# A change to a kernel

A Trainium2 kernel in raw Bass. Each change is traced through the code before it is run; then its result is given, and at the end why.

## The inputs

From the reference program:

~~~python
D_MODEL = 1024
BATCH = 1
SEQ = 1024
DEPTH = 1
CHUNK = 64
RET_HEADS = 8
RET_DQK = 64
RET_DV = 128
SB_HEADS = 8
SB_DH = 64
SB_BLOCK = 128
D_FF = 4 * D_MODEL
ROPE_BASE = 10000.0
EPS = 1e-6
RET_QK = RET_HEADS * RET_DQK
RET_V = RET_HEADS * RET_DV
SB_W = SB_HEADS * SB_DH
IN_SPLITS = (RET_QK, RET_QK, RET_V, RET_V, SB_W, SB_W, SB_W, D_MODEL, D_MODEL)
D_IN = 2 * RET_QK + 2 * RET_V + 3 * SB_W + 2 * D_MODEL
kernel_name = "hybrid_retention_stickbreaking_block"
_drawn_inputs = setup_inputs
def setup_inputs(seed: int = 0) -> dict:
    key = jax.random.key(seed)
    ks = jax.random.split(key, 18)
    nrm = jax.random.normal
    f32 = jnp.float32
    x = nrm(ks[0], (BATCH, SEQ, D_MODEL), f32)
    c = nrm(ks[1], (BATCH, D_MODEL), f32)
    offset = jax.random.randint(ks[2], (BATCH, 1), 0, 256, dtype=jnp.int32) * CHUNK
    positions = (offset + jnp.arange(SEQ, dtype=jnp.int32)[None, :]).astype(jnp.int32)
    ada_w = nrm(ks[3], (DEPTH, D_MODEL, 6 * D_MODEL), f32) * D_MODEL ** -0.5
    ada_b = 0.01 * nrm(ks[4], (DEPTH, 6 * D_MODEL), f32)
    pre_mix_g = 1.0 + 0.02 * nrm(ks[5], (DEPTH, D_MODEL), f32)
    post_mix_g = 1.0 + 0.02 * nrm(ks[6], (DEPTH, D_MODEL), f32)
    pre_ffn_g = 1.0 + 0.02 * nrm(ks[7], (DEPTH, D_MODEL), f32)
    post_ffn_g = 1.0 + 0.02 * nrm(ks[8], (DEPTH, D_MODEL), f32)
    w_in = nrm(ks[9], (DEPTH, D_MODEL, D_IN), f32) * D_MODEL ** -0.5
    ret_gn_g = 1.0 + 0.02 * nrm(ks[10], (DEPTH, RET_V), f32)
    w_ret_branch = nrm(ks[11], (DEPTH, RET_V, D_MODEL), f32) * RET_V ** -0.5
    w_sb_branch = nrm(ks[12], (DEPTH, SB_W, D_MODEL), f32) * SB_W ** -0.5
    w_out = nrm(ks[13], (DEPTH, D_MODEL, D_MODEL), f32) * D_MODEL ** -0.5
    w_ff1 = nrm(ks[14], (DEPTH, D_MODEL, D_FF), f32) * D_MODEL ** -0.5
    w_ff2 = nrm(ks[15], (DEPTH, D_FF, D_MODEL), f32) * D_FF ** -0.5
    return {"x": x, "c": c, "positions": positions, "ada_w": ada_w, "ada_b": ada_b,
            "pre_mix_g": pre_mix_g, "post_mix_g": post_mix_g, "pre_ffn_g": pre_ffn_g,
            "post_ffn_g": post_ffn_g, "w_in": w_in, "ret_gn_g": ret_gn_g,
            "w_ret_branch": w_ret_branch, "w_sb_branch": w_sb_branch, "w_out": w_out,
            "w_ff1": w_ff1, "w_ff2": w_ff2}
def setup_inputs(seed=0):
    import zlib
    import numpy as np
    out = dict(_drawn_inputs(seed))
    spreads = {}
    factors = {'ada_b': 3.199,
     'pre_mix_g': 3.441,
     'post_mix_g': 4.805,
     'pre_ffn_g': 53.121,
     'post_ffn_g': 81.11,
     'ret_gn_g': 60.729}
    for name, (base, spread) in spreads.items():
        noise = np.random.default_rng([zlib.crc32(name.encode()), seed]).standard_normal(out[name].shape)
        drawn = base * np.exp(spread * noise) if base else spread * noise
        out[name] = __import__('jax').numpy.asarray(drawn.astype(out[name].dtype))
    for name, factor in factors.items():
        out[name] = (out[name] * factor).astype(out[name].dtype)
    return out
~~~

## The kernel

This version passes the check below. Parts that the changes do not touch are left out, as marked.

~~~python
import math
from contextlib import ExitStack
import numpy as np
import concourse.bass as bass
from concourse import mybir
P = 128
D = 1024
S = 1024
T = S // P
KC = D // P
HALF = 512
CHUNK = 64
# ... lines 13 to 16 left out
PIECE = 2048
RAW = PIECE // 2
STICK_G, STICK_TILES = 2, 16
# ... lines 20 to 25 left out
PC_STICK = 0
PC_GATE = PC_STICK + 3 * STICK_G
PC_RET = PC_GATE + 3 * GATE_G
# ... lines 29 to 32 left out
TL_STICK = 1
TL_GATE = TL_STICK + STICK_G * STICK_TILES
# ... lines 35 to 47 left out
ADA_V = 8
# ... lines 49 to 71 left out
STICK_BESIDE = {
    0: ((2, 0, 8), (3, 0, 8)), 1: ((4, 0, 8), (5, 0, 8)), 2: ((6, 0, 8),), 3: ((7, 0, 8), (8, 0, 8)), 4: ((9, 0, 8),),
    5: ((10, 0, 4),), 6: ((10, 4, 8),), 7: ((11, 0, 8),), 8: ((12, 0, 4),), 9: ((12, 4, 8),), 10: ((13, 0, 8),),
    12: ((14, 0, 5),), 13: ((14, 5, 8), (15, 0, 3)), 14: ((15, 3, 8),), 15: ((16, 0, 4),), 16: ((16, 4, 8),), 17: ((17, 0, 4),),
    18: ((17, 4, 8),), 19: ((18, 0, 8),), 20: ((19, 0, 8),), 21: ((20, 0, 8),), 22: ((21, 0, 8),),
    24: ((22, 0, 5),), 25: ((22, 5, 8), (23, 0, 3)), 26: ((23, 3, 8),), 27: ((24, 0, 8),), 28: ((25, 0, 8),), 29: ((26, 0, 4),),
    30: ((26, 4, 8),), 31: ((27, 0, 8),), 32: ((28, 0, 4),), 33: ((28, 4, 8),), 34: ((29, 0, 8),),
# ... lines 79 to 85 stand in the diff
P1, P4, P6, P5, P7, P3, P2 = range(7)
P_FSLOT = (0, 1, 2, 0, 1, 2, 0)
P_WSLOT = (0, 1, 2, 3, 0, 1, 2)
H_ORDER = ((0, 0), (0, 1), (1, 0), (1, 1), (2, 0), (2, 1), (3, 1), (3, 0))
H_TOKENS = tuple((c, th) for th in range(2) for c in range(4))
# ... lines 91 to 95 left out
class Steps:
    def __init__(self, eng, sem):
        self.eng, self.sem, self.n, self.add = eng, sem, 0, None
    def __call__(self, instruction):
        self.n += 1
        instruction.then_inc(self.sem, 1)
        self.eng.wait_ge(self.sem, self.n if self.add is None else self.add + self.n)
    def enter(self, it, per):
        self.add, self.first, self.per = it * per, self.n, per
    def leave(self, turns):
        assert self.n - self.first == self.per, (self.n - self.first, self.per)
        self.n, self.add = self.first + turns * self.per, None
def build_block(nc, x, wstream, ada, ada_rows, smalls, pos, ident, maskd, dprime, adab, postg, out, m1_dram, mods, x2_dram):
# ... lines 109 to 112 left out
    with ctx:
        def sem(name):
            return ctx.enter_context(nc.semaphore(name))
        def sb(name, shape, dt, c=ctx):
            return c.enter_context(nc.sbuf_tensor(name, shape, dt))
        w_hi = sb("w_hi", [P, 2, PIECE], f32r)
        w_lo = sb("w_lo", [P, 2, PIECE], f32r)
        raw = sb("raw", [P, 2, RAW], f32)
        id_f = sb("id_f", [P, P], f32)
        sm = sb("sm", [P, C_END], f32)
        scale2 = sb("scale2", [P, KC], f32)
        shift2 = sb("shift2", [P, KC], f32)
        silu_c = sb("silu_c", [P, KC], f32)
        tiny = sb("tiny", [P, 96], f32)
        ones = sb("ones", [P, 1], f32)
# ... lines 128 to 133 left out
        with ExitStack() as c:
            ada_s = sb("ada_s", [P, 2 * ADA_V, D], f32, c)
        with ExitStack() as c:
            hid = sb("hid", [P, 4, S], f32, c)
            w2 = sb("w2", [P, 4, RAW], f32, c)
# ... lines 139 to 146 left out
        with ExitStack() as c:
# ... lines 148 to 152 left out
            pos_i = sb("pos_i", [P, T], i32, c)
            pos_f = sb("pos_f", [P, T], f32, c)
            msk_f = sb("msk_f", [P, P], f32, c)
# ... lines 156 to 158 left out
        with ExitStack() as c:
# ... lines 160 to 166 left out
            sg = sb("sg", [P, 2, 2, HALF], f32, c)
            uu = sb("uu", [P, 2, 2, HALF + 8], f32, c)
            id_b = sb("id_b", [P, P], bf16, c)
            msk_b = sb("msk_b", [P, P], bf16, c)
            ada_r = sb("ada_r", [P, ADA_RING, RAW], f32, c)
# ... lines 172 to 198 left out
        w_hi4, w_lo4 = (w[:, :, :].rearrange("p a (b n) -> p (a b) n", b=2) for w in (w_hi, w_lo))
# ... lines 200 to 209 left out
        ps = ctx.enter_context(nc.psum_tensor("ps", [P, 8, HALF], f32))
        pg = ps[:, 0:4, :]
        px = ps[:, 4:8, :]
        o_banks = ps[:, 3:5, 0:RET_DV]
        s_banks = ps[:, 5:7, 0:P]
        kv_bank = ps[:, 7, 0:2 * RET_DV]
        def chunk_bank(u):
            return ps[:, 2 + u % 6 if u < 8 else 4 + (u - 8) % 3, :]
        def x_slot(i):
            return xs[:, (i + 4) % T, :]
        def ada_bank(v, hv):
            return px[0:1, (0, 2, 0, 0)[v] + hv, :]
        def qk_bank(t):
            return ps[:, (6, 7, 0, 1, 2, 3, 6, 7)[t], 0:256]
        def tile_bank(n):
# ... lines 225 to 231 stand in the diff
        gemm_done = sem("gemm_done")
        ev_act, ev_dve = sem("ev_act"), sem("ev_dve")
        ada_sum, n1_sc = sem("ada_sum"), sem("n1_sc")
        ada_acc, ada_row_in = sem("ada_acc"), [sem(f"ada_row_in{n}") for n in range(ADA_RING)]
        ada_mm, ada_ev, mods_out = sem("ada_mm"), sem("ada_ev"), sem("mods_out")
        act_own, dve_own = sem("act_own"), sem("dve_own")
        ang_ready, trig_done = sem("ang_ready"), sem("trig_done")
        n1_root, n1_x, n1_tr, n1_split = sem("n1_root"), sem("n1_x"), sem("n1_tr"), sem("n1_split")
        ada_in = [sem(f"ada_in{n}") for n in range(ADA_V + 1)]
        qk_low, ada_half = sem("qk_low"), sem("ada_half")
        z_done, sg_done, scan_done, a_done = sem("z_done"), sem("sg_done"), sem("scan_done"), sem("a_done")
        at_tr, at_ready, av_done = sem("at_tr"), sem("at_ready"), sem("av_done")
        sbt_ready, sbt_split, pad_set = sem("sbt_ready"), sem("sbt_split"), sem("pad_set")
        m1_out, m1_in, cols_in, cols_ready = sem("m1_out"), sem("m1_in"), sem("cols_in"), sem("cols_ready")
        dp_in, rot_done, qk_tr, qkT_ready = [sem("dp_in0"), sem("dp_in1")], sem("rot_done"), sem("qk_tr"), sem("qkT_ready")
        kdec_done, s_done, st_ready, kv_done = sem("kdec_done"), sem("s_done"), sem("st_ready"), sem("kv_done")
        state_done, o_done, o_copied = sem("state_done"), sem("o_done"), sem("o_copied")
        rvar_ready, rroot_done, rnorm_done = sem("rvar_ready"), sem("rroot_done"), sem("rnorm_done")
        sig_done, r_tr, r_gated, r_hi_done, r_lo_done = (
            sem("sig_done"), sem("r_tr"), sem("r_gated"), sem("r_hi_done"), sem("r_lo_done"))
        gl_mm, mix_hi, mix_lo = sem("gl_mm"), sem("mix_hi"), sem("mix_lo")
        rows_in, gtg_ready, x_in = sem("rows_in"), sem("gtg_ready"), [sem("x_in_lo"), sem("x_in_hi"), sem("x_in_last")]
        y_root, x2_root, x2_ready, x2_out, n2_x, n2_tr, n2_sc, n2_split = (
            sem("y_root"), sem("x2_root"), sem("x2_ready"), sem("x2_out"), sem("n2_x"), sem("n2_tr"), sem("n2_sc"), sem("n2_split"))
        ff_sq, ff_hi, ff_lo, ff_s = sem("ff_sq"), sem("ff_hi"), sem("ff_lo"), sem("ff_s")
        w2_in, ff_whi, ff_wlo, ff_t, ff_ev = [sem(f"w2_in{b}") for b in range(4)], sem("ff_whi"), sem("ff_wlo"), sem("ff_t"), sem("ff_ev")
        fin_root, fin_x2 = sem("fin_root"), sem("fin_x2")
        fin_ready, out_done, rows2_in = sem("fin_ready"), sem("out_done"), sem("rows2_in")
        gtg2_ready = sem("gtg2_ready")
        block = ctx.enter_context(nc.Block())
        @block.sync
        def _(sp):
            def load(src, slot, after):
                if after is not None:
                    sp.wait_ge(*after)
                sp.dma_start(raw[:, slot, :], src).then_inc(raw_full[slot], 16)
            xv = x.rearrange("(t p) d -> p t d", p=P)
            def x_load(n, lo, hi):
# ... lines 270 to 275 stand in the diff
            x_load(1, 2, 4)
            for n in range(ADA_V - 1):
                ada_load(n, 2 * n, 2 * n + 2)
            for n in range(ADA_V - 1, ADA_V + 1):
                ada_load(n, n + 7, n + 8)
            def piece_in(n):
                for h in range(2):
                    load(wstream[2 * n + h, :, :], h, (w_split, 4 * n + 2 * h - 2))
            def ada_rows_in(lo, hi):
                for m in range(lo, hi):
                    if m >= ADA_RING:
                        sp.wait_ge(ada_acc, m - ADA_RING + 1)
                    sp.dma_start(ada_r[:, m % ADA_RING, :], ada_rows[m, :, :]).then_inc(ada_row_in[m % ADA_RING], 16)
# ... lines 289 to 291 left out
            for n in range(2, PC_GATE + 3):
                piece_in(n)
            ada_rows_in(0, 6)
            piece_in(PC_GATE + 3)
            ada_rows_in(6, 12)
            piece_in(PC_GATE + 4)
            ada_rows_in(12, 19)
            piece_in(PC_GATE + 5)
            ada_rows_in(19, 26)
            piece_in(PC_GATE + 6)
            ada_rows_in(26, 32)
            with sp.Fori(PC_GATE + 7, PC_FF) as n:
# ... lines 304 to 308 left out
            def ff_second(g, b, after):
                sp.wait_ge(*after)
                sp.dma_start(w2[:, b, :], unit(g, 4 + b)).then_inc(w2_in[b], 16)
# ... lines 312 to 315 left out
            sp.wait_ge(gemm_done, TL_FF)
            sp.dma_start(xb[:, 3, :], x.rearrange("(t p) d -> p t d", p=P)[:, 7, :]).then_inc(x_in[2], 16)
            for b in range(4):
                ff_second(0, b, (gemm_done, TL_FF))
            with sp.Fori(1, FF_G) as g:
# ... lines 321 to 328 left out
            for t in range(T):
                sp.wait_ge(fin_ready, t + 1)
                sp.dma_start(ov[:, t, :], y[:, t, :]).then_inc(out_done, 16)
            sp.wait_ge(out_done, 16 * T)
        @block.gpsimd
        def _(pool):
            def piece(n, use, slot, free):
                if free is not None:
                    pool.wait_ge(gemm_done, free)
                for h in range(2):
                    part = slice(h * RAW, (h + 1) * RAW)
                    pool.wait_ge(raw_full[h], 16 * use)
                    nc.gpsimd.tensor_tensor(w_hi[:, slot, part], raw[:, h, :], zero[:, 0:1].broadcast_to([P, RAW]), ALU.add).then_inc(w_split, 1)
                    pool.wait_ge(w_split, 4 * n + 2 * h + 1)
                    nc.gpsimd.tensor_tensor(w_lo[:, slot, part], raw[:, h, :], w_hi[:, slot, part].bitcast(f32),
# ... lines 344 to 355 stand in the diff
                piece(PC_GATE + j, RAW_GATE // 2 + j + 1, j % 2, TL_GATE + free)
            with pool.Fori(0, RET_G // 2) as g:
                for j, slot, free in ((0, 0, -4), (1, 1, 0), (2, 0, 8), (3, 1, 16), (4, 0, 20), (5, 1, 28)):
                    piece(PC_RET + 6 * g + j, RAW_RET // 2 + 6 * g + j + 1, slot,
                          TL_RET + 2 * RET_TILES * g + free)
            with pool.Fori(0, MERGE_G) as g:
                for j, slot, free in ((0, 0, -4), (1, 1, 0)):
                    piece(PC_MERGE + 2 * g + j, RAW_MERGE // 2 + 2 * g + j + 1, slot,
                          TL_MERGE + MERGE_TILES * g + free)
            for j in range(5):
                piece(PC_OUT + j, RAW_OUT // 2 + j + 1, j % 2, TL_OUT + OUT_TILES * (j - 1))
            for j in range(5, OUT_G):
                for h in range(2):
                    part = slice(h * RAW, (h + 1) * RAW)
                    pool.wait_ge(out_whi, 2 * (j - 5) + h + 1)
                    nc.gpsimd.tensor_tensor(w_lo[:, j % 2, part], raw[:, h, :], w_hi[:, j % 2, part].bitcast(f32),
# ... lines 372 to 377 left out
            def ff_group(g):
# ... lines 379 to 400 left out
                for c in range(2):
                    low(g, FF_UNITS + c, c, raw[:, c, :])
                pool.wait_ge(ff_wlo, FF_UNITS * g + FF_UNITS + 2)
            for c in range(4):
                low(0, c, c, raw[:, c % 2, :])
            ff_group(0)
            with pool.Fori(1, FF_G - 1) as g:
                for c in range(2, 4):
                    low(g, c, c, raw[:, c - 2, :])
                ff_group(g)
            for c in range(2, 4):
                low(FF_G - 1, c, c, raw[:, c - 2, :])
# ... lines 413 to 417 left out
        def _(pe):
            def tile(outp, lhs, rhs, chunks, sem=gemm_done, ready=None):
# ... lines 420 to 426 left out
                last.then_inc(sem, 1)
            def piece_T(n, slot, xh, xl, free, banks=pg, chunks=KC, cols=256, order=TT, after=None):
                pe.wait_ge(w_split, 4 * n + 4)
                for j, (m, th) in enumerate(order):
                    if free(j) is not None:
                        pe.wait_ge(*free(j))
                    tile(banks[:, j % 4, :],
                         lambda k: tuple(w[:, slot, k * cols + m * P:k * cols + (m + 1) * P] for w in (w_hi, w_lo)),
# ... lines 435 to 438 left out
            def piece_N(n, slot, xh, xl, free, chunks=KC, cols=256, after=None, tiles=range(T), bank=lambda t: pg[:, t % 4, 0:256], ready=None):
                pe.wait_ge(w_split, 4 * n + 4)
                for t in tiles:
                    if free(t) is not None:
                        pe.wait_ge(*free(t))
                    tile(bank(t),
                         lambda k: (xh[:, k, t * P:(t + 1) * P], xl[:, k, t * P:(t + 1) * P]),
                         lambda k: tuple(w[:, slot, k * cols:(k + 1) * cols] for w in (w_hi, w_lo)),
                         chunks, ready=ready if t == tiles[0] else None)
# ... lines 448 to 454 stand in the diff
                if u in (0, 8):
                    pe.wait_ge(n1_x, 4 * (th + 1))
                if u in (6, 7):
                    pe.wait_ge(n1_split, 2 * (u - 5))
                if u >= 11:
                    pe.wait_ge(n1_split, 2 * (u - 2))
                for q in range(4):
                    last = nc.tensor.transpose(chunk_bank(u)[:, q * P:(q + 1) * P],
                                               x_slot(4 * th + q)[:, c * P:(c + 1) * P], id_f[:, :])
                last.then_inc(n1_tr, 1)
            def ada_columns(v, rows_, vector, start, stop):
                for c in range(KC):
                    last = nc.tensor.matmul(ps[:, 0, v * KC + c:v * KC + c + 1], rows_[:, c * P:(c + 1) * P], vector,
                                            start=(start and c == 0), stop=stop, skip_group_check=True)
                return last
            def ada_slice(n):
                v, k = divmod(n, ADA_V)
# ... lines 472 to 491 stand in the diff
                return nc.tensor.matmul(outp, lo, r_hi_, start=False, stop=stop)
            def scores(U):
                G, k = divmod(U, N_UNITS)
                i, b0, b1, diagonal = UNITS[k]
                w = (b1 - b0) * P
# ... lines 497 to 508 left out
                if diagonal:
                    for h in range(2):
                        nc.tensor.matmul(z_bank(2 * U + h, w)[:, w - P:w], id_b[:, :], msk_b[:, :], start=False, stop=True).then_inc(z_done, 1)
            def weights_transposed(U):
# ... lines 513 to 516 left out
                for h in range(2):
                    for b in range(b1 - b0):
                        last = nc.tensor.transpose(px[:, h, b * P:(b + 1) * P], sg[:, U % 2, h, b * P:(b + 1) * P], id_f[:, :])
# ... lines 520 to 538 left out
            def stick_tile(n, k0=0, k1=KC):
                kind, at, tok = STICK_TILE[n]
                piece = 3 * (at // 2) + 2 * (at % 2) if kind in "qk" else 3 * at + 1 if kind == "v" else PC_GATE
                slot = piece % 2
                if k0 == 0:
                    pe.wait_ge(w_split, 4 * piece + 4)
                    if n >= 4:
                        pe.wait_ge(*((ev_act, EA_STICK + n - 1) if STICK_TILE[n - 2][0] in "va" else (qk_low, LOW_AFTER[n - 1])))
                for k in range(k0, k1):
                    if kind == "v":
                        l, r_ = ((a[:, k, tok * P:(tok + 1) * P] for a in (a_hi, a_lo)), (w[:, slot, k * 256:(k + 1) * 256] for w in (w_hi, w_lo)))
                    else:
                        m, th = ("qk".index(kind), tok) if kind in "qk" else TT[tok]
                        l, r_ = ((w[:, slot, k * 256 + m * P:k * 256 + (m + 1) * P] for w in (w_hi, w_lo)),
# ... lines 553 to 556 left out
            def gate_tile(j):
                m, th = TT[j]
                pe.wait_ge(w_split, 4 * (PC_GATE + 1) + 4)
# ... lines 560 to 563 left out
                tile(pg[:, j, :], lambda k: tuple(w[:, 1, k * 256 + m * P:k * 256 + (m + 1) * P] for w in (w_hi, w_lo)),
# ... lines 565 to 588 left out
            def ada_row(v):
# ... lines 590 to 592 left out
                for hv in range(2):
                    last = nc.tensor.matmul(ada_bank(v, hv), ones[:, 0:1], acc[:, v, hv, :], start=True, stop=True)
                last.then_inc(ada_mm, 1)
            for g in range(GATE_G):
                ea, ev = EA_GATE + 8 * g, EV_GATE + 8 * g
                n = PC_GATE + 3 * g
# ... lines 599 to 610 left out
            def ret_group(g, sub, it):
                ea, ev = EA_RET + 8 * g, EV_RET + 12 * g
                n = PC_RET + 3 * g
                def qk_transposed(i):
# ... lines 615 to 617 left out
                    for m in range(2):
                        last = nc.tensor.transpose(px[:, i % 2, m * P:(m + 1) * P], qk[:, i, m * P:(m + 1) * P], id_f[:, :])
# ... lines 620 to 634 left out
                def g_steps(lo, hi):
                    for step in range(lo, hi):
                        (m, th), k = TT[step // KC], step % KC
                        out_ = pg[:, step // KC, :]
                        (wh, wl), (xh, xl) = ((a[:, sub, k * 256 + m * P:k * 256 + (m + 1) * P] for a in (w_hi, w_lo)),
# ... lines 640 to 673 left out
            def r_transposed(g, u):
# ... lines 675 to 678 left out
                for q in range(4):
                    last = nc.tensor.transpose(px[:, u % 2, q * P:(q + 1) * P],
                                               qk[:, 4 * th + q, h * P:(h + 1) * P], id_f[:, :])
# ... lines 682 to 693 left out
            def h2_transposed(u):
# ... lines 695 to 698 left out
                for q in range(4):
                    src = xb[:, q, c * P:(c + 1) * P] if th else x_lo[:, 2 * q + c // 4, (c % 4) * P:(c % 4 + 1) * P]
                    last = nc.tensor.transpose(px[:, u % 4, q * P:(q + 1) * P], src, id_f[:, :])
# ... lines 702 to 755 left out
            def ff_last(g):
                ev = FF_EVS * g
                ff_hidden(g, H_TOKENS)
                for n in range(16):
                    t, d = divmod(n, 2)
                    bank = ps[:, (n + 4) % 8, :]
# ... lines 762 to 783 left out
                    last.then_inc(gemm_done, 1)
            ff_group(0)
            with pe.Fori(1, FF_G - 1) as g:
                ff_group(g)
            ff_last(FF_G - 1)
# ... lines 789 to 801 stand in the diff
                own(nc.scalar.activation(sq[:, :], x_slot(i), ACT.Square, scale=D ** -0.5, accum_out=tiny[:, i:i + 1]))
            def root_x(th):
                nc.scalar.activation(tiny[:, 16 + 4 * th:20 + 4 * th], tiny[:, 4 * th:4 * th + 4], ACT.Sqrt,
                                     bias=tiny[:, 91:92]).then_inc(n1_root, 1)
            def scale_x(u):
                c = u % KC
                act.wait_ge(n1_tr, u + 1)
                nc.scalar.activation(chunk_bank(u), chunk_bank(u), ACT.Identity, bias=shift1[:, c:c + 1],
                                     scale=scale1[:, c:c + 1]).then_inc(n1_sc, 1)
# ... lines 811 to 819 stand in the diff
                if 2 <= u < 6:
                    square_x(u + 2)
            root_x(1)
            def high(n):
                kind, at, tok = STICK_TILE[n]
                bank = tile_bank(n)
                act.wait_ge(gemm_done, TL_STICK + n + 1)
                if kind == "v":
                    nc.scalar.activation(vs[:, at, tok, :, :].rearrange("p a d -> p (a d)"), bank[:, 0:256], ACT.Copy).then_inc(ev_act, 1)
                elif kind == "a":
                    m, th = TT[tok]
                    nc.scalar.activation(m1s[:, m, th * HALF:(th + 1) * HALF], bank, ACT.Sigmoid).then_inc(ev_act, 1)
# ... lines 832 to 840 stand in the diff
            for u in CHUNKS_AFTER[1]:
                scale_x(u)
            for U in range(ALL_UNITS + 3):
                if U >= 3 and (U - 3) % N_UNITS in LAST_UNIT:
                    G, k = divmod(U - 3, N_UNITS)
                    i = UNITS[k][0]
                    act.wait_ge(av_done, T * G + i + 1)
                    nc.scalar.activation(sbt_f[:, G, i * P:(i + 1) * P], px[:, 2, 0:P], ACT.Copy).then_inc(sbt_ready, 1)
                if 2 <= U < ALL_UNITS + 2:
# ... lines 850 to 852 left out
                    nc.scalar.activation(aT[:, :, 0:w], px[:, 0:2, 0:w], ACT.Copy).then_inc(at_ready, 1)
                if U < ALL_UNITS:
                    _, b0, b1, _ = UNITS[U % N_UNITS]
                    w = (b1 - b0) * P
                    for h in range(2):
                        z = z_bank(2 * U + h, w)
                        act.wait_ge(z_done, 2 * U + h + 1)
                        nc.scalar.activation(uu[:, U % 2, h, HALF - w:HALF], z, ACT.Sigmoid, scale=-1.0).then_inc(sg_done, 1)
                        nc.scalar.activation(sg[:, U % 2, h, 0:w], z, ACT.Sigmoid).then_inc(sg_done, 1)
                if late is not None:
                    piece_high(late, 1)
                    late = None
                for n, _, k1 in STICK_BESIDE.get(U, ()):
                    if k1 == KC:
                        high(n)
                        if n in SLOT_FREE:
                            piece_high(SLOT_FREE[n], 0)
# ... lines 870 to 872 left out
            def row_out(v):
                act.wait_ge(ada_mm, 1 + v + 1)
                for hv in range(2):
                    nc.scalar.activation(acc[0:1, v, hv, :], ada_bank(v, hv), ACT.Copy).then_inc(ada_ev, 1)
# ... lines 877 to 895 left out
            def ret_group(g, sub):
                act.dma_start(dp[:, sub, :, :], dprime[ds(g, 1), :, :, :].rearrange("a p h n -> (a p) h n")).then_inc(dp_in[sub], 16)
                tl = TL_RET + RET_TILES * g
                for i in range(T):
                    act.wait_ge(gemm_done, tl + 8 + i + 1)
                    nc.scalar.activation(vr[:, i, :], pg[:, i % 4, 0:256], ACT.Copy).then_inc(ev_act, 1)
                    act.wait_ge(qk_tr, 8 * g + i + 1)
                    nc.scalar.activation(qkT[:, i, :], px[:, i % 2, 0:256], ACT.Copy).then_inc(qkT_ready, 1)
                for i in range(T):
                    act.wait_ge(o_done, 8 * g + i + 1)
                    nc.scalar.activation(qk[:, i, :].rearrange("p (h n) -> p h n", h=2),
                                         o_banks, ACT.Copy).then_inc(o_copied, 1)
                act.wait_ge(rvar_ready, 2 * g + 2)
                nc.scalar.activation(tiny[:, 48:64], tiny[:, 32:48], ACT.Sqrt).then_inc(rroot_done, 1)
# ... lines 910 to 914 left out
                for u in range(4):
                    th, h = divmod(u, 2)
                    act.wait_ge(r_gated, 4 * g + u + 1)
                    nc.scalar.activation(r_hi[:, ds(2 * g + h, 1), th * HALF:(th + 1) * HALF].rearrange("p a n -> p (a n)"),
                                         wide[:, u % 2, :], ACT.Copy).then_inc(r_hi_done, 1)
# ... lines 920 to 930 left out
            for u, (c, cols) in enumerate(MIX):
                act.wait_ge(gl_mm, 2 + (12 if u < 6 else 14 if u < 8 else 16))
                nc.scalar.activation(a_hi[:, c, cols], m1[:, c, cols], ACT.Copy).then_inc(mix_hi, 1)
# ... lines 934 to 941 left out
            def root_mean_square(src, mean, root, sem, squares=scratch):
                own(nc.scalar.activation(squares, src, ACT.Square, scale=D ** -0.5, accum_out=mean))
                nc.scalar.activation(root, mean, ACT.Sqrt, bias=tiny[:, 91:92]).then_inc(sem, 1)
            def square_y(t):
                act.wait_ge(ev_act, EA_OUT + (16 if t < 4 else 29 + t - 4))
                root_mean_square(y[:, t, :], tiny[:, t:t + 1], tiny[:, 16 + t:17 + t], y_root)
            def square_x2(t):
                act.wait_ge(x2_ready, t + 1)
                act.dma_start(x2_dram[:, t, :], y[:, t, :]).then_inc(x2_out, 16)
                root_mean_square(y[:, t, :], tiny[:, 8 + t:9 + t], tiny[:, 24 + t:25 + t], x2_root)
            def scale_h2(u):
                c = u % KC
                act.wait_ge(n2_tr, u + 1)
                nc.scalar.activation(px[:, u % 4, :], px[:, u % 4, :], ACT.Identity, bias=shift2[:, c:c + 1],
                                     scale=scale2[:, c:c + 1]).then_inc(n2_sc, 1)
            def out_high(j, h):
                act.wait_ge(raw_full[h], 16 * (RAW_OUT // 2 + j + 1))
                act.wait_ge(gemm_done, TL_OUT + OUT_TILES * (j - 1))
                nc.scalar.activation(w_hi[:, j % 2, h * RAW:(h + 1) * RAW], raw[:, h, :], ACT.Copy).then_inc(out_whi, 1)
            def ff_high(c):
                act.wait_ge(raw_full[c % 2], 16 * (RAW_FF // 2 + c // 2 + 1))
                act.wait_ge(gemm_done, TL_FF - 4 if c < 2 else TL_FF)
                nc.scalar.activation(w_hi4[:, c, :], raw[:, c % 2, :], ACT.Copy).then_inc(ff_whi, 1)
            act.wait_ge(cols_ready, 1)
            for e in range(OUT_TILES * OUT_G):
# ... lines 967 to 971 left out
                nc.scalar.activation(y[:, 4 * (e // 16) + q, p * 256:(p + 1) * 256], pg[:, e % 4, 0:256], ACT.Copy).then_inc(ev_act, 1)
# ... lines 973 to 1001 left out
            def w_high(slot, src, free, *ready):
                act.wait_ge(*ready)
                act.wait_ge(gemm_done, free)
                nc.scalar.activation(w_hi4[:, slot, :], src, ACT.Copy).then_inc(ff_whi, 1)
            def w_first(g, c):
                w_high(c, raw[:, c % 2, :], TL_FF + FF_TILES * g + C_FREE[c], raw_full[c % 2], 16 * (RAW_FF // 2 + c // 2 + 1) + 32 * g)
# ... lines 1008 to 1014 left out
            def ff_group(g):
# ... lines 1016 to 1019 left out
                def f_high(i, src, *ready):
                    act.wait_ge(*ready)
                    act.wait_ge(gemm_done, tl + F_FREE[i])
                    nc.scalar.activation(f_hi[:, P_FSLOT[i], :, :], src, ACT.Copy).then_inc(ff_hi, 1)
# ... lines 1024 to 1060 left out
            def ff_last(g):
                tl = TL_FF + FF_TILES * g
                def f_high(dst, src, free, sq):
                    act.wait_ge(ff_sq, 8 * g + sq)
                    act.wait_ge(gemm_done, free)
                    nc.scalar.activation(dst, src, ACT.Copy).then_inc(ff_hi, 1)
# ... lines 1067 to 1092 left out
            for t in range(T):
                act.wait_ge(ff_ev, FF_EVS * (FF_G - 1) + 2 * t + 2)
                root_mean_square(y[:, t, :], tiny[:, t:t + 1], tiny[:, 16 + t:17 + t], fin_root, t4)
        @block.vector
        def _(dve):
            own = Steps(dve, dve_own)
            V = nc.vector
            dve.sem_inc(gl_mm, 2)
            V.memset(ones[:, :], 1.0)
# ... lines 1102 to 1110 stand in the diff
            dve.wait_ge(c_ready, 2)
            for i in range(T):
                last = V.tensor_scalar(ang[:, i, :], sm[:, C_FREQ:C_FREQ + 32], pos_f[:, i:i + 1], None, ALU.mult)
            own(last)
            big = 1.5 * 2.0 ** 23
            own(V.tensor_scalar(angk[:, :, :], ang[:, :, :], 1.0 / (2 * math.pi), big, ALU.mult, ALU.add))
            own(V.tensor_scalar(angk[:, :, :], angk[:, :, :], big, None, ALU.subtract))
            rest = 2 * math.pi
            for bits in (6, 15, 24, 40):
                part = math.floor(rest * 2.0 ** bits) / 2.0 ** bits if bits < 40 else float(np.float32(rest))
                rest -= part
                own(V.scalar_tensor_tensor(ang[:, :, :], angk[:, :, :], -part, ang[:, :, :], ALU.mult, ALU.add))
            pi = float(np.nextafter(np.float32(math.pi), np.float32(0)))
# ... lines 1124 to 1135 stand in the diff
                    continue
# ... lines 1137 to 1143 stand in the diff
                    last = V.scalar_tensor_tensor(sums, ada_s[:, n, :], silu_c[:, k:k + 1], sums, ALU.mult, ALU.add)
# ... lines 1145 to 1151 stand in the diff
            V.tensor_tensor(shift1[:, :], ps[:, 0, KC:2 * KC], sm[:, C_ADAB:C_ADAB + 8], ALU.add).then_inc(ada_ev, 1)
            def split_x(u):
                th, c = divmod(u, KC)
                cols = slice(th * HALF, (th + 1) * HALF)
                dve.wait_ge(n1_sc, u + 1)
                V.tensor_copy(a_hi[:, c, cols], chunk_bank(u)).then_inc(n1_split, 1)
                dve.wait_ge(n1_split, 2 * u + 1)
# ... lines 1159 to 1165 stand in the diff
                dve.wait_ge(ev_act, EA_STICK + n + 1)
                V.scalar_tensor_tensor(qk_lo[at % 2][:, m, cols], tile_bank(n), 1.0 if m else SB_DH ** -0.5,
                                       qk_hi[at % 2][:, m, cols].bitcast(f32), ALU.mult, ALU.subtract).then_inc(qk_low, 1)
            low(0)
            low(1)
# ... lines 1171 to 1173 left out
            for U in range(ALL_UNITS):
# ... lines 1175 to 1183 left out
                for h in range(2):
                    run = uu[:, slot, h, HALF - w:HALF if diagonal else HALF + 1][:, ::-1]
                    dve.wait_ge(sg_done, 4 * U + 2 * h + 1)
                    V.tensor_tensor_scan(run, run, run, 1.0, ALU.mult, ALU.bypass).then_inc(scan_done, 1)
# ... lines 1188 to 1192 left out
                V.tensor_tensor(sg[:, slot, :, 0:w], sg[:, slot, :, 0:w], uu[:, slot, :, HALF - w + 1:HALF + 1], ALU.mult).then_inc(a_done, 1)
# ... lines 1194 to 1203 left out
            def ada_step(m):
# ... lines 1205 to 1207 left out
                for e in range(2):
# ... lines 1209 to 1214 left out
                    if k == 0:
                        last = V.tensor_scalar(sums, part, silu_c[:, 0:1], None, ALU.mult)
                    else:
                        last = V.scalar_tensor_tensor(sums, part, silu_c[:, k:k + 1], sums, ALU.mult, ALU.add)
                    last.then_inc((ada_half, ada_acc)[e], 1)
            dve.wait_ge(at_tr, ALL_UNITS)
            for g in range(GATE_G):
                for m in range(12, 28) if g else range(4):
                    ada_step(m)
                for j in range(8):
# ... lines 1225 to 1228 left out
                    V.tensor_tensor(dst, pg[:, j % 4, :], dst, ALU.mult).then_inc(ev_dve, 1)
# ... lines 1230 to 1232 left out
            def ret_group(g, sub, it):
# ... lines 1234 to 1236 left out
                for i in range(T):
# ... lines 1238 to 1242 left out
                    V.tensor_tensor(dst, psum4(i), cos, ALU.mult)
                    V.tensor_tensor(tmp, psum4(i)[:, :, ::-1, :], sin, ALU.mult).then_inc(ev_dve, 1)
# ... lines 1245 to 1248 left out
                for i in range(T):
                    dve.wait_ge(qk_tr, 8 * g + i + 1)
                    for h in range(2):
                        part = qk[:, i, P + 64 * h:P + 64 * h + 64]
                        last = V.tensor_scalar(part, part, sm[:, ds(C_KDEC + 2 * g + h, 1)], None, ALU.mult)
# ... lines 1254 to 1263 left out
                for i in range(T):
# ... lines 1265 to 1267 left out
                    V.tensor_tensor(st_sb[:, i % 2, :, :], s_banks, dp[:, sub, :, :], ALU.mult).then_inc(st_ready, 1)
                    if i < T - 1:
# ... lines 1270 to 1272 left out
                        else:
# ... lines 1274 to 1276 left out
                            V.scalar_tensor_tensor(state[:, i % 2, :], state[:, (i - 1) % 2, :], sm[:, ds(C_CHUNK + g, 1)], kv_bank,
                                                   ALU.mult, ALU.add).then_inc(state_done, 1)
# ... lines 1279 to 1281 left out
                own(last)
                V.tensor_tensor(mv[:, :, :, 0], st6[:, :, :, 1], st6[:, :, :, 4], ALU.add)
                V.tensor_tensor(dev, st6[:, :, :, 1], st6[:, :, :, 4], ALU.subtract)
                own(V.tensor_tensor(mv[:, :, :, 1], st6[:, :, :, 2], st6[:, :, :, 5], ALU.add))
                V.tensor_scalar(mv[:, :, :, 0], mv[:, :, :, 0], 0.5, None, ALU.mult)
                own(V.scalar_tensor_tensor(dev, dev, 0.25, dev, ALU.mult, ALU.mult))
                own(V.scalar_tensor_tensor(mv[:, :, :, 1], mv[:, :, :, 1], 1.0 / RET_DV, dev, ALU.mult, ALU.add))
                for h in range(2):
                    V.tensor_scalar(tiny[:, 32 + 8 * h:40 + 8 * h], mv[:, h, :, 1], sm[:, ds(C_ROW2 + 2 * g + h, 1)], EPS,
                                    ALU.mult, ALU.add).then_inc(rvar_ready, 1)
                dve.wait_ge(rroot_done, g + 1)
                own(V.reciprocal(tiny[:, 64:80], tiny[:, 48:64]))
                for h in range(2):
                    last = V.tensor_scalar(tiny[:, 64 + 8 * h:72 + 8 * h], tiny[:, 64 + 8 * h:72 + 8 * h],
                                           sm[:, ds(C_ROW + 2 * g + h, 1)], None, ALU.mult)
                own(last)
                for i in range(T):
                    for h in range(2):
                        part = qk[:, i, h * P:(h + 1) * P]
                        V.tensor_scalar(part, part, mv[:, h, i, 0:1], tiny[:, 64 + 8 * h + i:65 + 8 * h + i],
                                        ALU.subtract, ALU.mult).then_inc(rnorm_done, 1)
                for j in range(4):
                    m, th = TT[j]
                    dve.wait_ge(sig_done, 4 * g + j + 1)
                    V.scalar_tensor_tensor(gT[:, m, th * HALF:(th + 1) * HALF], pg[:, j % 4, :], sm[:, ds(C_GN + 2 * g + m, 1)],
                                           wide[:, j % 2, :], ALU.mult, ALU.mult).then_inc(ev_dve, 1)
# ... lines 1308 to 1314 left out
                for u in range(4):
# ... lines 1316 to 1321 left out
                    V.tensor_tensor(wide[:, u % 2, :], px[:, u % 2, :], gT[:, h, th * HALF:(th + 1) * HALF], ALU.mult).then_inc(r_gated, 1)
# ... lines 1323 to 1326 left out
            with dve.Fori(0, RET_G // 2) as it:
                own.enter(it, 12)
                for sub in range(2):
                    ret_group(2 * it + sub, sub, it)
            own.leave(RET_G // 2)
            def merge(g, after=None):
                for j in range(4):
# ... lines 1334 to 1338 left out
                    V.tensor_tensor(gate[:, j % 2, :], px[:, j, :], gate[:, j % 2, :], ALU.mult).then_inc(ev_dve, 1)
# ... lines 1340 to 1349 left out
            own(V.tensor_tensor(scale2[:, :], scale2[:, :], sm[:, C_ADAB + 32:C_ADAB + 40], ALU.add))
            own(V.scalar_tensor_tensor(scale2[:, :], scale2[:, :], 1.0, sm[:, C_PREFFN:C_PREFFN + KC], ALU.add, ALU.mult))
            V.tensor_tensor(shift2[:, :], shift2[:, :], sm[:, C_ADAB + 24:C_ADAB + 32], ALU.add).then_inc(cols_ready, 1)
# ... lines 1353 to 1357 left out
            own(V.tensor_tensor(gtg1, gtg1, x_hi[:, 0:2, :], ALU.add))
            V.tensor_tensor(gtg1, gtg1, x_hi[:, 2:4, :], ALU.mult).then_inc(gtg_ready, 1)
# ... lines 1360 to 1362 left out
            def add_y(t):
                dve.wait_ge(y_root, t + 1)
                own(V.reciprocal(tiny[:, 32 + t:33 + t], tiny[:, 16 + t:17 + t]))
                own(V.scalar_tensor_tensor(halves(y[:, t, :]), halves(y[:, t, :]), tiny[:, 32 + t:33 + t], gtg1, ALU.mult, ALU.mult))
# ... lines 1367 to 1369 left out
            def norm_x2(t):
                dve.wait_ge(x2_root, t + 1)
                dve.wait_ge(x2_ready, t + 1)
                own(V.reciprocal(tiny[:, 40 + t:41 + t], tiny[:, 24 + t:25 + t]))
                if t == 4:
                    dve.wait_ge(gemm_done, TL_FF)
                V.tensor_scalar(halves(xb[:, t - 4, :]) if t >= 4 else x_tile(t), halves(y[:, t, :]),
                                tiny[:, 40 + t:41 + t], None, ALU.mult).then_inc(n2_x, 1)
# ... lines 1378 to 1389 left out
            def second_gate_row():
                dve.wait_ge(rows2_in, 48)
                own(V.tensor_tensor(gtg2[:, :], gtg2[:, :], adab2, ALU.add))
                V.tensor_tensor(gtg2[:, :], gtg2[:, :], postg2, ALU.mult).then_inc(gtg2_ready, 1)
                dve.wait_ge(gtg2_ready, 1)
            def finish(t):
                dve.wait_ge(fin_root, t + 1)
                own(V.reciprocal(tiny[:, 32 + t:33 + t], tiny[:, 16 + t:17 + t]))
                own(V.scalar_tensor_tensor(y[:, t, :], y[:, t, :], tiny[:, 32 + t:33 + t], gtg2[:, :], ALU.mult, ALU.mult))
# ... lines 1399 to 1401 left out
            def ff_group(g):
# ... lines 1403 to 1407 left out
                def evict(i, t, bank, th, d, op, before):
                    dst = y[:, 4 * th + t, d * HALF:(d + 1) * HALF]
                    dve.wait_ge(gemm_done, tl + 8 + 4 * i + t + 1)
                    if first and before == ev:
                        if op == ALU.subtract:
                            V.tensor_scalar(dst, bank, -1.0, None, ALU.mult).then_inc(ff_ev, 1)
# ... lines 1414 to 1454 left out
            def ff_last(g):
# ... lines 1456 to 1460 left out
                for n in range(16):
# ... lines 1462 to 1464 left out
                    V.tensor_tensor(dst, dst, ps[:, (n + 4) % 8, :], ALU.add).then_inc(ff_ev, 1)
# ... lines 1466 to 1472 left out
def weight_pieces(w_in, w_ret, w_sb, w_out, w_ff1, w_ff2):
# ... lines 1474 to 1479 left out
    ps = []
    for g in range(STICK_G):
        a, b = 256 * g, 256 * g + 128
        ps += [tall(w_in, (at["qs"] + a, 128), (at["ks"] + a, 128)), tall(w_in, (at["vs"] + a, 256)),
               tall(w_in, (at["qs"] + b, 128), (at["ks"] + b, 128))]
    for g in range(GATE_G):
        ps += [tall(w_in, (at["as"] + 512 * g + 256 * j, 256)) for j in range(2)] + [flat(w_sb, 0, 512 * g)]
    for g in range(RET_G):
        ps += [tall(w_in, (at["qr"] + 128 * g, 128), (at["kr"] + 128 * g, 128)),
               tall(w_in, (at["vr"] + 256 * g, 256)), tall(w_in, (at["gr"] + 256 * g, 256))]
    for g in range(MERGE_G):
        ps += [tall(w_in, (at["ar"] + 256 * g, 256)), tall(w_ret, (256 * g, 256))]
    ps += [tall(w_out, (256 * g, 256)) for g in range(4)] * 2
    for g in range(FF_G):
        units = [w_ff1[:, a:a + P].reshape(KC, P, P).transpose(1, 0, 2).reshape(P, RAW) for a in range(512 * g, 512 * g + 512, P)]
        units += [w_ff2[a:a + 256, d:d + HALF].reshape(2, P, HALF).transpose(1, 0, 2).reshape(P, RAW)
                  for a in (512 * g, 512 * g + 256) for d in (0, HALF)]
        ps += [np.concatenate(units[j:j + 2], axis=1) for j in range(0, 8, 2)]
# ... lines 1498 to 1513 left out
def kernel(x, c, positions, ada_w, ada_b, pre_mix_g, post_mix_g, pre_ffn_g, post_ffn_g,
# ... lines 1515 to 1517 left out
    A = lambda a: np.asarray(a)
# ... lines 1519 to 1522 left out
    smalls = np.concatenate([cols(A(c)[0]), cols(A(pre_mix_g)[0]), cols(A(pre_ffn_g)[0])] + [cols(ab[v]) for v in range(6)]
# ... lines 1524 to 1549 left out
~~~

## The check

Each version is built for the chip and then run in the instruction-level simulator with its race detector on. The run must end, and the outputs must be finite and agree with the reference within bounds. A version can fail by a data race, a semaphore race, a deadlock, NaN or inf, wrong values, a read of memory that it has not written, or a refusal by the build. The simulator fills memory that was never written with NaN and refuses most reads of bytes that still belong to an earlier tile.

## Change 1, to the kernel above

~~~diff
--- before.py
+++ after.py
@@ -79,7 +79,7 @@
     36: ((30, 0, 5),), 37: ((30, 5, 8), (31, 0, 3)), 38: ((31, 3, 8),), 39: ((32, 0, 4),), 40: ((32, 4, 8),), 41: ((33, 0, 4),),
     42: ((33, 4, 8),), 43: ((34, 0, 4),), 44: ((34, 4, 8),), 45: ((35, 0, 4),), 46: ((35, 4, 8),)}
 CHUNKS_AFTER = {1: (8, 9, 10), 2: (11, 12, 13), 3: (14, 15)}
-ADA_PE = (2, 5, 8, 11, 14, 15)
+ADA_PE = (2, 10)
 ADA_RING = 3
 ADA_ORDER = (1, 0, 2, 4, 3, 5)
 TT = ((0, 0), (1, 0), (0, 1), (1, 1))
@@ -225,7 +225,7 @@
             return ps[:, n, :] if n < 2 else ps[:, 3, :] if n % 2 == 0 else ps[:, 7, :]
         def z_bank(x, w):
             return ps[:, x % 3, 0:w]
-        smalls_in, x_rows_in, c_ready = sem("smalls_in"), [sem(f"x_rows_in{n}") for n in range(6)], sem("c_ready")
+        smalls_in, masks_in, n1_recip, x_rows_in, c_ready = sem("smalls_in"), sem("masks_in"), sem("n1_recip"), [sem(f"x_rows_in{n}") for n in range(6)], sem("c_ready")
         raw_full = [sem("raw_full0"), sem("raw_full1")]
         zero_set = sem("zero_set")
         w_split, stick_whi, out_whi = sem("w_split"), sem("stick_whi"), sem("out_whi")
@@ -270,6 +270,8 @@
                 sp.dma_start(xs[:, (lo + 4) % T:(hi + 3) % T + 1, :], xv[:, lo:hi, :]).then_inc(x_rows_in[n], 16)
             def ada_load(n, lo, hi):
                 sp.dma_start(ada_s[:, lo:hi, :], ada[lo:hi, :, :].rearrange("k p n -> p k n")).then_inc(ada_in[n], 16)
+            sp.dma_start(sm[:, :], smalls[:, :]).then_inc(smalls_in, 16)
+            sp.dma_start(pos_i[:, :], pos[:, :]).then_inc(smalls_in, 16)
             load(wstream[0, :, :], 0, None)
             load(wstream[1, :, :], 1, None)
             x_load(0, 0, 2)
@@ -344,12 +346,10 @@
                                             ALU.subtract).then_inc(w_split, 1)
             nc.gpsimd.memset(zero[:, :], 0.0).then_inc(zero_set, 1)
             pool.wait_ge(zero_set, 1)
-            piece(0, 1, 0, TL_STICK)
-            piece(1, 2, 1, TL_STICK)
-            for n in range(2, PC_GATE + 2):
+            for n in range(PC_GATE + 2):
                 for h in range(2):
                     part = slice(h * RAW, (h + 1) * RAW)
-                    pool.wait_ge(stick_whi, 2 * (n - 2) + h + 1)
+                    pool.wait_ge(stick_whi, 2 * n + h + 1)
                     nc.gpsimd.tensor_tensor(w_lo[:, n % 2, part], raw[:, h, :], w_hi[:, n % 2, part].bitcast(f32),
                                             ALU.subtract).then_inc(w_split, 2)
             for j, free in ((2, 4), (3, 8), (4, 16), (5, 20)):
@@ -448,7 +448,7 @@
                     if after:
                         after(t)
             pe.sem_inc(gemm_done, 1)
-            pe.wait_ge(smalls_in, 64)
+            pe.wait_ge(masks_in, 32)
             pe.wait_ge(dve_own, 1)
             def x_transposed(u):
                 th, c = divmod(u, KC)
@@ -472,20 +472,21 @@
                 if n == 2:
                     pe.wait_ge(c_ready, 2)
                 pe.wait_ge(ada_in[n // 2 if n < 15 else 8], 16)
-                return ada_columns(v, ada_s[:, n, :], silu_c[:, k:k + 1], n == 2, n == 15)
+                return ada_columns(v, ada_s[:, n, :], silu_c[:, k:k + 1], n == 2, False)
             def ada_summed(v):
-                pe.wait_ge(ada_sum, 6 if v == 0 else 10)
-                return ada_columns(v, sg[:, v, :, :].rearrange("p h n -> p (h n)"), ones[:, 0:1], False, v == 0)
+                pe.wait_ge(ada_sum, 7 if v == 0 else 14)
+                return ada_columns(v, sg[:, v, :, :].rearrange("p h n -> p (h n)"), ones[:, 0:1], False, True)
             ada_slice(2)
             for u in range(6):
                 x_transposed(u)
-            ada_slice(5)
+            def keep_busy(n):
+                for q in range(n):
+                    nc.tensor.transpose(ps[:, 1, q % 4 * P:(q % 4 + 1) * P], x_slot(q % 4)[:, 0:P], id_f[:, :])
             ada_summed(0)
-            ada_slice(8)
-            ada_slice(11)
-            ada_slice(14)
-            ada_summed(1)
-            ada_slice(15).then_inc(ada_mm, 1)
+            ada_slice(10)
+            keep_busy(20)
+            ada_summed(1).then_inc(ada_mm, 1)
+            keep_busy(12)
             def passes(outp, hi, lo, r_hi_, r_lo_, start, stop):
                 nc.tensor.matmul(outp, hi, r_hi_, start=start, stop=False)
                 nc.tensor.matmul(outp, hi, r_lo_, start=False, stop=False)
@@ -789,13 +790,16 @@
         @block.scalar
         def _(act):
             own = Steps(act, act_own)
-            act.dma_start(sm[:, :], smalls[:, :]).then_inc(smalls_in, 16)
-            act.dma_start(pos_i[:, :], pos[:, :]).then_inc(smalls_in, 16)
-            act.dma_start(id_f[:, :], ident[:, :]).then_inc(smalls_in, 16)
-            act.dma_start(msk_f[:, :], maskd[:, :]).then_inc(smalls_in, 16)
-            act.wait_ge(smalls_in, 64)
+            act.dma_start(id_f[:, :], ident[:, :]).then_inc(masks_in, 16)
+            act.dma_start(msk_f[:, :], maskd[:, :]).then_inc(masks_in, 16)
+            act.wait_ge(smalls_in, 32)
             nc.scalar.activation(silu_c[:, :], sm[:, C_C:C_C + KC], ACT.Sigmoid).then_inc(c_ready, 1)
             act.wait_ge(dve_own, 1)
+            def piece_high(n, h):
+                act.wait_ge(raw_full[h], 16 * (n + 1))
+                nc.scalar.activation(w_hi[:, n % 2, h * RAW:(h + 1) * RAW], raw[:, h, :], ACT.Copy).then_inc(stick_whi, 1)
+            piece_high(0, 0)
+            piece_high(0, 1)
             def square_x(i):
                 if i in (0, 2) or i >= 4:
                     act.wait_ge(x_rows_in[i // 2 if i < 4 else i - 2], 16)
@@ -811,9 +815,14 @@
             for i in range(4):
                 square_x(i)
             root_x(0)
+            act.wait_ge(n1_recip, 1)
+            for i in range(4):
+                nc.scalar.activation(x_slot(i), x_slot(i), ACT.Copy, scale=tiny[:, 24 + i:25 + i]).then_inc(n1_x, 1)
             act.wait_ge(ang_ready, 2)
             nc.scalar.activation(sinT[:, :, :], ang[:, :, :], ACT.Sin).then_inc(trig_done, 1)
             nc.scalar.activation(cosT[:, :, :], angk[:, :, :], ACT.Sin, bias=tiny[:, 90:91], scale=-1.0).then_inc(trig_done, 1)
+            piece_high(1, 0)
+            piece_high(1, 1)
             act.wait_ge(ada_ev, 2)
             for u in range(KC):
                 scale_x(u)
@@ -832,9 +841,6 @@
                 else:
                     nc.scalar.activation(qk_hi[at % 2][:, "qk".index(kind), tok * HALF:(tok + 1) * HALF], bank, ACT.Copy,
                                          scale=SB_DH ** -0.5 if kind == "q" else 1.0).then_inc(ev_act, 1)
-            def piece_high(n, h):
-                act.wait_ge(raw_full[h], 16 * (n + 1))
-                nc.scalar.activation(w_hi[:, n % 2, h * RAW:(h + 1) * RAW], raw[:, h, :], ACT.Copy).then_inc(stick_whi, 1)
             late = None
             high(0)
             high(1)
@@ -1102,9 +1108,7 @@
             V.memset(tiny[:, 90:91], math.pi / 2)
             V.memset(tiny[:, 91:92], EPS)
             own(V.memset(uu[:, :, :, HALF:HALF + 1], 1.0))
-            dve.wait_ge(smalls_in, 64)
-            V.tensor_copy(id_b[:, :], id_f[:, :])
-            own(V.tensor_copy(msk_b[:, :], msk_f[:, :]))
+            dve.wait_ge(smalls_in, 32)
             own(V.tensor_copy(pos_f[:, :], pos_i[:, :]))
             dve.wait_ge(c_ready, 1)
             V.tensor_tensor(silu_c[:, :], silu_c[:, :], sm[:, C_C:C_C + KC], ALU.mult).then_inc(c_ready, 1)
@@ -1124,12 +1128,12 @@
             V.tensor_scalar(ang[:, :, :], ang[:, :, :], pi, -pi, ALU.min, ALU.max).then_inc(ang_ready, 1)
             dve.wait_ge(ang_ready, 1)
             V.scalar_tensor_tensor(angk[:, :, :], ang[:, :, :], -1.0, ang[:, :, :], ALU.mult, ALU.max).then_inc(ang_ready, 1)
-            def norm_x(th):
+            dve.wait_ge(masks_in, 32)
+            V.tensor_copy(id_b[:, :], id_f[:, :])
+            own(V.tensor_copy(msk_b[:, :], msk_f[:, :]))
+            def recip_x(th):
                 dve.wait_ge(n1_root, th + 1)
-                a = 4 * th
-                own(V.reciprocal(tiny[:, 24 + a:28 + a], tiny[:, 16 + a:20 + a]))
-                for i in range(a, a + 4):
-                    V.tensor_scalar(x_slot(i), x_slot(i), tiny[:, 24 + i:25 + i], None, ALU.mult).then_inc(n1_x, 1)
+                V.reciprocal(tiny[:, 24 + 4 * th:28 + 4 * th], tiny[:, 16 + 4 * th:20 + 4 * th]).then_inc(n1_recip, 1)
             done = 0
             for n in range(2 * ADA_V):
                 if n in ADA_PE:
@@ -1137,7 +1141,7 @@
                 v, k = divmod(n, ADA_V)
                 sums = sg[:, v, :, :].rearrange("p h n -> p (h n)")
                 dve.wait_ge(ada_in[n // 2], 16)
-                if k == 0 or n == 9:
+                if k == 0:
                     last = V.tensor_scalar(sums, ada_s[:, n, :], silu_c[:, k:k + 1], None, ALU.mult)
                 else:
                     dve.wait_ge(ada_sum, done)
@@ -1145,7 +1149,7 @@
                 last.then_inc(ada_sum, 1)
                 done += 1
                 if n == 1:
-                    norm_x(0)
+                    recip_x(0)
             dve.wait_ge(ada_mm, 1)
             own(V.tensor_tensor(scale1[:, :], ps[:, 0, 0:KC], sm[:, C_ADAB + 8:C_ADAB + 16], ALU.add))
             V.scalar_tensor_tensor(scale1[:, :], scale1[:, :], 1.0, sm[:, C_PREMIX:C_PREMIX + KC], ALU.add, ALU.mult).then_inc(ada_ev, 1)
@@ -1159,7 +1163,10 @@
                 V.tensor_tensor(a_lo[:, c, cols], chunk_bank(u), a_hi[:, c, cols].bitcast(f32), ALU.subtract).then_inc(n1_split, 1)
             for u in range(KC):
                 split_x(u)
-            norm_x(1)
+            recip_x(1)
+            dve.wait_ge(n1_recip, 2)
+            for i in range(4, T):
+                V.tensor_scalar(x_slot(i), x_slot(i), tiny[:, 24 + i:25 + i], None, ALU.mult).then_inc(n1_x, 1)
             def low(n):
                 kind, at, tok = STICK_TILE[n]
                 m, cols = "qk".index(kind), slice(tok * HALF, (tok + 1) * HALF)
~~~

### Trace

1. Diff inventory, in order.
 - `ADA_PE` shrinks to `(2, 10)`.
 - New semaphores `masks_in` and `n1_recip`.
 - SP now loads `sm` and `pos_i` on `smalls_in` (total 32).
 - Pool does only the low halves of pieces 0 and 1, gated by `stick_whi` at `2 * n + h + 1`.
 - PE waits `masks_in` 32. It runs slices 2 and 10 and waits `ada_sum` 7 and 14. It gains `keep_busy` transposes into bank 1.
 - ACT loads `id_f` and `msk_f` on `masks_in`, writes `w_hi` for pieces 0 and 1, and scales x tiles 0 to 3.
 - DVE moves the `id_b`/`msk_b` copies, replaces `norm_x` with `recip_x`, takes 14 ada slices, and scales x tiles 4 to 7.

2. Counts of `ada_sum`. DVE skips n = 2 and 10. For v = 0 it runs 0, 1, 3, 4, 5, 6, 7, which is 7 increments. For v = 1 it runs 8, 9, 11, 12, 13, 14, 15, which makes 14. PE waits 7 and 14, so the sums match. The first op of each v is now k = 0 (n = 0 and n = 8), a plain `tensor_scalar` that initialises `sums`, so dropping `or n == 9` is consistent.

3. Which load does each slice wait for? SP issues `for n in range(ADA_V - 1): ada_load(n, 2 * n, 2 * n + 2)`, so `ada_in[0..6]` cover slices 0 to 13. The next loop, `for n in range(ADA_V - 1, ADA_V + 1): ada_load(n, n + 7, n + 8)`, gives `ada_in[7]` slice 14 and `ada_in[8]` slice 15. DVE waits `dve.wait_ge(ada_in[n // 2], 16)`.
 - n = 0 waits index 0, correct.
 - n = 9 waits index 4 (slices 8 and 9), correct.
 - n = 13 waits index 6, correct.
 - n = 14 waits index 7, correct.
 - n = 15 waits 15 // 2 = 7, which covers only slice 14.

4. Does anything else order slice 15 before the DVE read? Before the change, n = 15 belonged to PE, whose wait is `ada_in[n // 2 if n < 15 else 8]`. Now PE calls `ada_slice(2)` and `ada_slice(10)`, waiting `ada_in[1]` and `ada_in[5]`. No printed wait names `ada_in[8]`. The other DVE wait before the op is `ada_sum >= 13`, which is its own count. The loads of slices 14 and 15 come from one queue, but the Trainium skill's DMA page says two DMAs on the same queue are not ordered in completion; only the full semaphore count shows that data landed. The read of `ada_s[:, 15, :]` by `scalar_tensor_tensor` is therefore unordered with the DMA that writes it, on every run.

5. PE columns in bank 0. `start` is true only for n = 2, c = 0, which clears the bank's bits. Column 0..7 and 8..15 groups then overwrite on first write and add afterwards. For v = 1 the first write is slice 10 with `start=False`, onto clear bits, and `ada_summed(1)` adds. `ada_mm` goes up once after it; the DVE wait of 1 still holds.

6. `keep_busy` writes `ps[:, 1, ...]`. `chunk_bank` for u < 8 uses banks 2 to 7, and ada columns use bank 0. Bank 1's later user is tile 1, written by PE in order. It reads x tiles 0 to 3 after `n1_x >= 4`, waited in `x_transposed(0)`. DVE's read of bank 0 after `ada_mm` is in another bank, so the trailing 12 transposes do not collide with it.

7. Pieces 0 and 1. ACT's `piece_high(0, h)` waits `raw_full[h] >= 16` and raises `stick_whi` to 1 and 2. Pool waits 1, 2 for n = 0 and 3, 4 for n = 1, adding 2 per half to `w_split`, so PE's `4 * piece + 4` is met. SP's piece reload waits `4 * n + 2 * h - 2`, which for piece 1 is 2 and 4, reached after Pool's matching halves. Pool's wait on `stick_whi` also puts ACT's raw read before that reload. The call for piece 1 on SP is in left-out lines. No cycle appears: ACT reaches `piece_high(1, 0)` after piece 0's halves are already signalled.

8. Startup. `sm` and `pos_i` are both on `smalls_in`, total 32, waited by ACT and DVE. `id_f` and `msk_f` have `masks_in` 32, waited by PE and DVE. ACT, after issuing them, needs only `smalls_in` for its first activation, and SP issues those loads first without a wait. PE's `dve_own >= 1` is met by the `uu` memset.

9. x scaling. DVE's `recip_x(0)` needs `n1_root` 1, from ACT's `root_x(0)`, which precedes ACT's `n1_recip` wait. ACT then raises `n1_x` to 4. DVE's second four come after `n1_root` 2, which ACT issues after its own four, so the thresholds 4 and 8 stay unambiguous. DVE waits `n1_recip` 2 before reading its own reciprocal. The new ACT copy takes a `[P, 1]` fp32 scale, a form the ScalarE page of the Trainium skill allows.

10. Ranking. The one fault found is slice 15: a DVE read and a DMA write of `ada_s[:, 15, :]` with no ordering. The DVE chain takes over a microsecond per slice, so the bytes may well have landed and values could look right, but the race detector judges ordering. An unlanded read would be a read of memory not yet written, which is less likely to be the report. The forecast is a data race.

Verdict before the run: it fails with a data race (chance of passing: 4 in 100).

### Result

The version failed with a data race.

~~~text
RaceCondition: Single-core race (core 0)
READ(ada_s) without proper synchronization with prior op WRITE(ada_s) that updates ada_in8 to 16, but this READ only waited on ada_in8 >= 0. The prior op is SDMA packets on HWDGE queue of SP (qSPDynamicHW) engines 0,1,2,3,4,5,6,7,8,9,10,11,12,13,14,15 (#14 on engine 0).
Prior Instruction I-66 :  SP DMACopy out=[dt.float32@ada_s_set+15360:[[16384, 128], [1, 1024]]] in=[dt.float32@ada_set+1966080:[[1024, 128], [1, 1024]]] queue=qSPDynamicHW mode=Copy oob_is_err=True cce_op=AluOpType.bypass single_packet=False ant_dge_precooked=True  update:S[ada_in8]+=16
Current Instruction I-10645 : DVE TensorScalarPtr wait:S[ada_sum]>=13 out=[dt.float32@sg_set+1024:[[2048, 128], [1, 1024]]] in=[dt.float32@ada_s_set+15360:[[16384, 128], [1, 1024]], dt.float32@silu_c_set+7:[[8, 128], [1, 1]], dt.float32@sg_set+1024:[[2048, 128], [1, 1024]]] op0=AluOpType.mult reverse0=False op1=AluOpType.add reverse1=False apply_transpose=False is_tensor_scalar_addr=False is_scalar_tensor_tensor=True is_tensor_tensor_scan=False negate_second_output=False  update:S[ada_sum]++1
~~~

## Trying a fix

Steps 3 and 4 found this fault: the message's DVE read waits only `ada_sum` >= 13, while I-66 fills slice 15 (offset 15360 = 15 * 1024) under `ada_in8`. DVE's wait needs the index PE already uses, `n // 2 if n < 15 else 8`.

~~~diff
--- before.py
+++ after.py
@@ -1141,5 +1141,5 @@
                 v, k = divmod(n, ADA_V)
                 sums = sg[:, v, :, :].rearrange("p h n -> p (h n)")
-                dve.wait_ge(ada_in[n // 2], 16)
+                dve.wait_ge(ada_in[n // 2 if n < 15 else 8], 16)
                 if k == 0:
                     last = V.tensor_scalar(sums, ada_s[:, n, :], silu_c[:, k:k + 1], None, ALU.mult)
~~~

The DVE read of slice 15 now follows the full count of `ada_in[8]`, raised by the load that writes it. SP issues that load without a wait on DVE, so no cycle arises, and no count or space changes. The remaining risk is a second fault hidden behind this one, in the moved x scaling, the `w_hi` halves of pieces 0 and 1, or the bank 1 transposes; their printed waits appear to match. Chance of passing: 80 in 100.

The patched version passed the check.

The pass confirms that waiting on slice 15's own load cures the fault. The patch adds no more order than needed and gives up no part of the change: n = 14 still waits on index 7. The try's phrase "waits only `ada_sum` >= 13" is too narrow, since DVE also waits for `ada_in[7]` before that read, though that covers slice 14. The patched version was not run on a chip.

## Why change 1 failed

The deciding rule is in the Trainium skill's DMA page: only the full count shows that a DMA's data landed, and sharing a queue with an earlier DMA does not order their completion. Before the change PE took slice 15, and its own wait in `ada_slice` protected the read. By that rule a chip could be harmed too: a late slice would put whatever those bytes held before into the sum. How often it would be late was not run.

The trace in hindsight. The forecast of a data race was right, and steps 3 and 4 decided it.

One phrase in step 4 is false: "No printed wait names `ada_in[8]`". The expression in `ada_slice` can still select index 8, but the calls shown pass only 2 and 10. The conclusion stands.

The failing run settles slice 15 only. The patched version keeps the rest of the change, so the parts with `keep_busy`, `stick_whi` and `n1_recip`, which the trace had cleared, gave no reported fault there. Step 7 noted that SP's call for piece 1 is in left-out lines.

To carry over. When a work item moves from one engine to another, compare the wait it had on the old engine with the wait it gets on the new one. Evaluate each semaphore index for the items where the load loop changes its grouping.
